# A change to a kernel

A Trainium2 kernel in Tile for eight cores. Each change is traced through the code before it is run; then its result is given, and at the end why.

## The reference

~~~python
import jax, jax.numpy as jnp
from jax import lax
import numpy as np
D_MODEL = 2048
BATCH = 1
SEQ = 512
DEPTH = 1
D_RWKV = D_MODEL // 2
D_POOL = D_MODEL - D_RWKV
HEAD_SIZE = 64
N_HEADS = D_RWKV // HEAD_SIZE
DECAY_LORA = 64
ICLR_LORA = 64
VRES_LORA = 32
POOL_WINDOWS = (2, 4, 8, 16)
N_POOL_GROUPS = len(POOL_WINDOWS)
POOL_GROUP_DIM = D_POOL // N_POOL_GROUPS
D_PLE = 256
N_SHIFT = 3 * D_RWKV + DECAY_LORA + ICLR_LORA
N_IN = N_SHIFT + D_RWKV + 2 * D_POOL
RMS_EPS = 1e-6
GN_EPS = 64e-5
KK_EPS = 1e-12
kernel_name = "hybrid_rwkv7_multiscale_pool_trunk"
def rms_norm(x, g):
    xf = x.astype(jnp.float32)
    y = xf * lax.rsqrt(jnp.mean(xf * xf, axis=-1, keepdims=True) + RMS_EPS)
    return (y * g.astype(jnp.float32)).astype(x.dtype)
def token_shift(s):
    return jnp.pad(s, ((0, 0), (1, 0), (0, 0)))[:, :-1]
def wkv7_scan(r, w, k, v, kk, a):
    B, T, H, N = r.shape
    def step(S, inp):
        r_t, w_t, k_t, v_t, kk_t, a_t = inp
        sa = jnp.einsum('bhvk,bhk->bhv', S, -kk_t)
        S = (S * w_t[:, :, None, :]
             + sa[..., None] * (kk_t * a_t)[:, :, None, :]
             + v_t[..., None] * k_t[:, :, None, :])
        y_t = jnp.einsum('bhvk,bhk->bhv', S, r_t)
        return S, y_t
    xs = tuple(jnp.moveaxis(t, 1, 0) for t in (r, w, k, v, kk, a))
    S0 = jnp.zeros((B, H, N, N), jnp.float32)
    _, ys = lax.scan(step, S0, xs)
    return jnp.moveaxis(ys, 0, 1)
def head_group_norm(y, w, b):
    B, T, H, N = y.shape
    mean = jnp.mean(y, axis=-1, keepdims=True)
    var = jnp.mean(jnp.square(y - mean), axis=-1, keepdims=True)
    yn = (y - mean) * lax.rsqrt(var + GN_EPS)
    return yn.reshape(B, T, H * N) * w.astype(jnp.float32) + b.astype(jnp.float32)
def causal_multiscale_pool(u):
    B, T, _ = u.shape
    ug = u.astype(jnp.float32).reshape(B, T, N_POOL_GROUPS, POOL_GROUP_DIM)
    c = jnp.cumsum(ug, axis=1)
    pos = jnp.arange(1, T + 1, dtype=jnp.float32)
    means = []
    for g, win in enumerate(POOL_WINDOWS):
        cg = c[:, :, g]
        prev = jnp.pad(cg, ((0, 0), (win, 0), (0, 0)))[:, :T]
        cnt = jnp.minimum(pos, jnp.float32(win))
        means.append((cg - prev) / cnt[None, :, None])
    mean = jnp.stack(means, axis=2)
    return mean - ug
def setup_float32(seed: int = 0) -> dict:
    key = jax.random.key(0)
    ks = jax.random.split(key, 24)
    f32 = jnp.float32
    nrm = lambda k, s, sc: jax.random.normal(k, s, f32) * sc
    L = DEPTH
    return {
        "x": nrm(ks[0], (BATCH, SEQ, D_MODEL), 1.0),
        "p": nrm(ks[1], (DEPTH, BATCH, SEQ, D_PLE), 1.0),
        "norm_g": 1.0 + nrm(ks[2], (L, D_MODEL), 0.02),
        "w_in": nrm(ks[3], (L, D_MODEL, N_IN), D_MODEL ** -0.5),
        "mu": jax.random.uniform(ks[4], (L, N_SHIFT), f32),
        "w0": jax.random.uniform(ks[5], (L, D_RWKV), f32, minval=-6.0, maxval=1.0),
        "w_up": nrm(ks[6], (L, DECAY_LORA, D_RWKV), 0.1 * DECAY_LORA ** -0.5),
        "a0": nrm(ks[7], (L, D_RWKV), 0.1),
        "a_up": nrm(ks[8], (L, ICLR_LORA, D_RWKV), 0.1 * ICLR_LORA ** -0.5),
        "v0": nrm(ks[9], (L - 1, D_RWKV), 0.1),
        "v_down": nrm(ks[10], (L - 1, D_RWKV, VRES_LORA), D_RWKV ** -0.5),
        "v_up": nrm(ks[11], (L - 1, VRES_LORA, D_RWKV), 0.5 * VRES_LORA ** -0.5),
        "k_k": 0.85 + nrm(ks[12], (L, D_RWKV), 0.02),
        "k_a": 1.0 + nrm(ks[13], (L, D_RWKV), 0.02),
        "r_k": nrm(ks[14], (L, N_HEADS, HEAD_SIZE), 0.1),
        "ln_w": 1.0 + nrm(ks[15], (L, D_RWKV), 0.02),
        "ln_b": nrm(ks[16], (L, D_RWKV), 0.01),
        "w_pool": nrm(ks[17], (L, N_POOL_GROUPS, POOL_GROUP_DIM, POOL_GROUP_DIM), POOL_GROUP_DIM ** -0.5),
        "pool_scale": 0.5 + nrm(ks[18], (L, D_POOL), 0.05),
        "w_out": nrm(ks[19], (L, D_MODEL, D_MODEL), D_MODEL ** -0.5),
        "w_ple": nrm(ks[20], (L, D_PLE, D_MODEL), D_PLE ** -0.5),
        "w_pg": nrm(ks[21], (L, D_MODEL, D_MODEL), D_MODEL ** -0.5),
        "b_pg": nrm(ks[22], (L, D_MODEL), 0.01),
        "final_g": 1.0 + nrm(ks[23], (D_MODEL,), 0.02),
    }
def reference_float32(x, p, norm_g, w_in, mu, w0, w_up, a0, a_up, v0, v_down, v_up, k_k, k_a, r_k,
              ln_w, ln_b, w_pool, pool_scale, w_out, w_ple, w_pg, b_pg, final_g):
    B, T, _ = x.shape
    dt = x.dtype
    f32 = jnp.float32
    v_first = None
    o1 = D_RWKV
    o2 = 2 * D_RWKV
    o3 = 3 * D_RWKV
    o4 = o3 + DECAY_LORA
    for i in range(DEPTH):
        h = rms_norm(x, norm_g[i])
        z = jnp.einsum('btd,dn->btn', h, w_in[i])
        zs = z[..., :N_SHIFT]
        g_rwkv = z[..., N_SHIFT:N_SHIFT + D_RWKV]
        u = z[..., N_SHIFT + D_RWKV:N_SHIFT + D_RWKV + D_POOL]
        g_pool = z[..., N_SHIFT + D_RWKV + D_POOL:]
        zs = zs + (token_shift(zs) - zs) * mu[i]
        r = zs[..., :o1]
        k = zs[..., o1:o2]
        v = zs[..., o2:o3]
        wd = zs[..., o3:o4]
        ad = zs[..., o4:]
        w_loglog = -jax.nn.softplus(-(w0[i] + jnp.tanh(wd) @ w_up[i])) - 0.5
        decay = jnp.exp(-jnp.exp(w_loglog.astype(f32)))
        a = jax.nn.sigmoid(a0[i] + ad @ a_up[i])
        if i == 0:
            v_first = v
        else:
            nu = jax.nn.sigmoid(v0[i - 1] + (v @ v_down[i - 1]) @ v_up[i - 1])
            v = v + (v_first - v) * nu
        kk = (k * k_k[i]).astype(f32).reshape(B, T, N_HEADS, HEAD_SIZE)
        kk = kk / jnp.maximum(jnp.linalg.norm(kk, axis=-1, keepdims=True), KK_EPS)
        k = k * (1.0 + (a - 1.0) * k_a[i])
        rh = r.astype(f32).reshape(B, T, N_HEADS, HEAD_SIZE)
        kh = k.astype(f32).reshape(B, T, N_HEADS, HEAD_SIZE)
        vh = v.astype(f32).reshape(B, T, N_HEADS, HEAD_SIZE)
        ah = a.astype(f32).reshape(B, T, N_HEADS, HEAD_SIZE)
        wh = decay.reshape(B, T, N_HEADS, HEAD_SIZE)
        y = wkv7_scan(rh, wh, kh, vh, kk, ah)
        y = head_group_norm(y, ln_w[i], ln_b[i])
        bonus = jnp.sum(rh * kh * r_k[i].astype(f32), axis=-1, keepdims=True) * vh
        y_rwkv = (y + bonus.reshape(B, T, D_RWKV)).astype(dt) * jax.nn.silu(g_rwkv)
        d = causal_multiscale_pool(u).astype(dt)
        y_pool = jnp.einsum('btgc,gcd->btgd', d, w_pool[i]).reshape(B, T, D_POOL)
        y_pool = y_pool * pool_scale[i] * jax.nn.silu(g_pool)
        y_mix = jnp.concatenate([y_rwkv, y_pool], axis=-1)
        x = x + jnp.einsum('btc,cd->btd', y_mix, w_out[i])
        gate = jax.nn.sigmoid(jnp.einsum('btd,de->bte', x, w_pg[i]) + b_pg[i])
        x = x + gate * jnp.einsum('btq,qd->btd', p[i], w_ple[i])
    return rms_norm(x, final_g)
_drawn_inputs = setup_float32
def setup_float32(seed=0):
    import zlib
    import numpy as np
    out = dict(_drawn_inputs(seed))
    spreads = {}
    factors = {'norm_g': 3.573,
     'w_up': 52.104,
     'a0': 3.607,
     'a_up': 3.809,
     'k_k': 200.0,
     'k_a': 7.509,
     'ln_w': 64.0,
     'ln_b': 200.0,
     'pool_scale': 21.985,
     'b_pg': 200.0,
     'final_g': 23.773,
     'p': 8.0,
     'w_ple': 8.0,
     'w_pg': 8.0}
    for name, (base, spread) in spreads.items():
        noise = np.random.default_rng([zlib.crc32(name.encode()), seed]).standard_normal(out[name].shape)
        drawn = base * np.exp(spread * noise) if base else spread * noise
        out[name] = __import__('jax').numpy.asarray(drawn.astype(out[name].dtype))
    for name, factor in factors.items():
        out[name] = (out[name] * factor).astype(out[name].dtype)
    return out
def setup_inputs():
    return {k: jnp.asarray(v).astype(jnp.bfloat16) for k, v in setup_float32(0).items()}
def reference(**inputs):
    out = reference_float32(**{k: v.astype(jnp.float32) for k, v in inputs.items()})
    return jax.tree.map(lambda v: v.astype(jnp.bfloat16), out)
~~~

## The kernel

This version passes the check below. Parts that the changes do not touch are left out, as marked.

~~~python
import math
import ml_dtypes
import numpy as np
import concourse.bass as bass
from concourse import mybir
BF = mybir.dt.bfloat16
F32 = mybir.dt.float32
ACT = mybir.ActivationFunctionType
ALU = mybir.AluOpType
C8 = ("core_a", "core_b", "hbm")
SYNC = mybir.DependencyInfo(mybir.DependencyClass.Sync, mybir.DependencyReason.DATA)
def input_shard_spec():
# ... lines 13 to 32 left out
LEVELS = (2, 4, 8, 16, 32)
def _consts():
    i = np.arange(128)
    row, col = i[:, None], i[None, :]
# ... lines 37 to 67 left out
def kernel(tc, ins, outs):
    nc = tc.nc
    V, S, G, P, Y = nc.vector, nc.scalar, nc.gpsimd, nc.tensor, nc.sync
    off, cst_np = _consts()
    ncst = cst_np.shape[1]
    cst_d = nc.inline_tensor(cst_np)
    band_d = nc.inline_tensor(_bands())
    out = outs[0]
    w_in = ins["w_in"][0].rearrange("(a p) n -> p a n", p=128)
# ... lines 77 to 79 left out
    ) as ps:
        def T(shape, dt, name):
            return sb.tile(shape, dt, name=name)
        def zt(name):
            return ps.tile([128, 512], F32, name=name, tag="z", bufs=2)
        def at(name):
            return ps.tile([128, 512], F32, name=name, tag="a", bufs=3)
        def trt(name):
# ... lines 88 to 105 stand in the diff
                sem = next(sem_iter)
# ... lines 107 to 136 stand in the diff
            pi = {n: i for i, n in enumerate(names)}
            for i, base in enumerate((0, 1024, 2048)):
                Y.dma_start(out=prow[i : i + 1, :], in_=ins["mu"][0:1, bass.ds(pid * 128 + base, 128)])
            G.dma_start(out=prow[3:4, :], in_=ins["mu"][0:1, 3072:3200])
# ... lines 141 to 146 stand in the diff
            G.memset(aup[0:64, :], 0.0)
            G.dma_start(out=wup[0:64, :], in_=ins["w_up"][0])
            G.dma_start(out=aup[64:128, :], in_=ins["a_up"][0])
# ... lines 150 to 228 stand in the diff
            V.tensor_copy(out=pc[:, 0:12], in_=pp[:, 0:12])
            def col(n):
                return pc[:, pi[n] : pi[n] + 1]
            pd = T([128, 16], F32, "pd")
            V.tensor_scalar(out=pd[:, 0:4], in0=pc[:, 0:4], scalar1=-1.0, scalar2=1.0, op0=ALU.mult, op1=ALU.add)
            V.tensor_scalar(out=pd[:, 4:6], in0=pc[:, 4:6], scalar1=0.5, scalar2=None, op0=ALU.mult)
            V.tensor_scalar(out=pd[:, 6:7], in0=col("k_a"), scalar1=0.5, scalar2=None, op0=ALU.mult)
# ... lines 236 to 247 left out
            S.copy(out=pT[:].rearrange("p a t -> p (a t)"), in_=ptp[:, 0:128])
            def zmm(acc, w, low=False):
                for kk in range(16):
                    if low and kk:
                        for k0 in range(kk - 1, kk + kk // 15):
                            P.matmul(
                                acc[:, 0:1], lhsT=w[:, KT[k0], :], rhs=hlg[:, 0, k0 : k0 + 1], start=False, stop=False
# ... lines 255 to 279 stand in the diff
            S.activation(out=rn[:], in_=rn[:], func=ACT.Ln, scale=65536.0)
            S.activation(out=rn[:], in_=rn[:], func=ACT.Exp, scale=-0.5, bias=lnb[:])
            kkn = T([128, 512], BF, "kkn")
            V.scalar_tensor_tensor(out=kkn[:], in0=k_s[:], scalar=col("k_k"), in1=rn[:], op0=ALU.mult, op1=ALU.mult)
            lz = at("lz")
            for kk in range(16):
                if kk == 15:
                    for k0 in range(16):
# ... lines 288 to 294 stand in the diff
            lzf = lzg[:].rearrange("p r t -> p (r t)")
            lt1 = wk.tile([128, 512], F32, name="lt1", tag="t1")
            V.tensor_scalar(out=lt1[:], in0=lzf, scalar1=pd[:, 3:4], scalar2=None, op0=ALU.mult)
            V.scalar_tensor_tensor(
                out=lt1[:, 1:512], in0=lzf[:, 0:511], scalar=pc[:, 3:4], in1=lt1[:, 1:512], op0=ALU.mult, op1=ALU.add
# ... lines 300 to 313 left out
            f0 = T([128, 1], F32, "f0")
            S.activation(out=f0[:], in_=pa0[:, 0:1], func=ACT.Tanh, scale=0.5, bias=pd[:, 5:6])
            V.tensor_scalar(out=f0[:], in0=f0[:], scalar1=pd[:, 6:7], scalar2=pd[:, 7:8], op0=ALU.mult, op1=ALU.add)
            V.tensor_scalar(out=f0[:], in0=f0[:], scalar1=k0f[:], scalar2=None, op0=ALU.mult)
            th = wk.tile([128, 512], F32, name="th", tag="th")
            S.activation(out=th[:], in_=pw[:], func=ACT.Tanh, scale=0.5, bias=pd[:, 4:5])
            V.tensor_scalar(out=th[:], in0=th[:], scalar1=1.0, scalar2=None, op0=ALU.add)
# ... lines 321 to 327 stand in the diff
            )
            eP = T([128, 8, 65], F32, "eP")
            G.memset(eP[:, :, 0:1], 1.0)
            sc3 = sc[:].rearrange("p (c t) -> p c t", c=8)
            S.activation(out=eP[:, :, 1:65], in_=sc3, func=ACT.Exp, scale=-CS)
            eN = T([128, 512], F32, "eN")
            S.activation(out=eN[:], in_=sc[:], func=ACT.Exp, scale=CS)
# ... lines 335 to 349 left out
            V.tensor_tensor(
                out=al[:], in0=kkn[:].rearrange("p (c t) -> p c t", c=8), in1=eP[:, :, 0:64], op=ALU.mult
# ... lines 352 to 365 stand in the diff
            )
            ar = T([128, 4, 2, 2, 128], BF, "ar")
            G.memset(ar[:], 0.0)
            for h in range(2):
                hs = slice(h * 64, h * 64 + 64)
                V.tensor_copy(out=ar[hs, :, h, 0, :], in_=al[hs].rearrange("p (w c) t -> p w (c t)", w=4))
                V.tensor_copy(out=ar[hs, :, h, 1, :], in_=rt[hs].rearrange("p (w c) t -> p w (c t)", w=4))
            rkm = T([128, 512], BF, "rkm")
# ... lines 374 to 380 stand in the diff
            V.tensor_tensor(out=bv[:], in0=bon[:], in1=v_s[:], op=ALU.mult)
            V.tensor_scalar(out=bv[:], in0=bv[:], scalar1=col("ln_b"), scalar2=None, op0=ALU.add)
            b_tc = T([128, 4, 2, 128], BF, "b_tc")
            k_tc = T([128, 4, 2, 128], BF, "k_tc")
            G.memset(b_tc[:], 0.0)
            G.memset(k_tc[:], 0.0)
# ... lines 387 to 392 left out
            for src, dst in ((bt, b_tc), (kt_, k_tc)):
# ... lines 394 to 396 left out
                for c in range(2):
                    cs = slice(c * 64, c * 64 + 64)
# ... lines 399 to 416 left out
            def mask(n):
                return C(n).unsqueeze(1).broadcast_to([128, 4, 128])
            R1 = T([128, 2, 4, 128], BF, "R1")
            Z = T([128, 2, 4, 128], BF, "Z")
            X = T([128, 2, 4, 128], BF, "X")
            H = T([128, 2, 4, 128], BF, "H")
# ... lines 423 to 429 stand in the diff
                    m2 = lambda n: C(n).unsqueeze(1).broadcast_to([128, 2, 128])
                    gb_ = at("gb_")
# ... lines 432 to 439 left out
                    gk_ = at("gk_")
# ... lines 441 to 445 left out
                    g4 = gk_[:].rearrange("p (h a t) -> p h a t", h=2, a=2)
# ... lines 447 to 453 stand in the diff
                xt_ = trt("xt_")
                for b in range(4):
                    P.transpose(xt_[:, b * 128 : (b + 1) * 128], Z[:, hf, b], C("ident"))
                S.copy(out=X[:, hf], in_=blocks(xt_[:, 0:512]))
                av = at("av")
                for b in range(4):
                    w, h = 2 * hf + b // 2, b % 2
                    P.matmul(
                        av[:, b * 64 : (b + 1) * 64], lhsT=ak[:, hf, b], rhs=vt[:, w, h], start=True, stop=True
                    )
                S.copy(
# ... lines 465 to 472 stand in the diff
                    V.tensor_tensor(out=H[:, hf], in0=blocks(lx[:]), in1=mask("h%d" % s), op=ALU.mult)
                    zn = at("zn")
                    for b in range(4):
                        P.matmul(zn[:, b * 128 : (b + 1) * 128], lhsT=H[:, hf, b], rhs=Z[:, hf, b], start=True, stop=True)
                    if s != LEVELS[-1]:
                        xn = at("xn")
                        for b in range(4):
                            P.matmul(
                                xn[:, b * 128 : (b + 1) * 128], lhsT=Z[:, hf, b], rhs=H[:, hf, b], start=True, stop=True
                            )
                        S.copy(out=X[:, hf], in_=blocks(xn[:]))
                    V.tensor_copy(out=Z[:, hf], in_=blocks(zn[:]))
            Qp = T([128, 4, 3, 64], BF, "Qp")
# ... lines 486 to 492 stand in the diff
                    P.matmul(
                        wu[:, b * 128 : (b + 1) * 128], lhsT=Z[:, hf, b],
# ... lines 495 to 497 left out
                S.mul(out=wz[:, 2 * hf : 2 * hf + 2, 0::3, :], in_=w5[:, :, :, 0, :], mul=-1.0)
                S.mul(out=wp[:, 2 * hf : 2 * hf + 2], in_=w5[:, :, :, 0, :], mul=-1.0)
# ... lines 500 to 514 left out
                mp = at("mp")
                for b in range(4):
                    w, c = 2 * hf + b // 2, b % 2
                    P.matmul(mp[:, b * 128 : (b + 1) * 128], lhsT=C("ident"), rhs=C("ident"), start=True, stop=False)
                    P.matmul(
                        mp[:, b * 128 : (b + 1) * 128], lhsT=wp[:, w].rearrange("p h f -> p (h f)"), rhs=b_tc[:, w, c],
# ... lines 521 to 575 stand in the diff
                    P.matmul(cp[:], lhsT=k_tc[:, w, ci], rhs=vt[:, w].rearrange("p h f -> p (h f)"), start=False, stop=(c == 0))
                    if c:
                        P.matmul(cp[:], lhsT=Mt[:, c], rhs=ST[:, c], start=False, stop=True)
                    V.scalar_tensor_tensor(
                        out=ST[:, c + 1], in0=cp[:], scalar=eP[:, c, 64:65], in1=C("ones"), op0=ALU.mult, op1=ALU.mult
# ... lines 581 to 586 left out
                for h in range(2):
                    o_ = yps[:, h * 64 : h * 64 + 64]
# ... lines 589 to 594 left out
                ws = slice(w * 128, (w + 1) * 128)
# ... lines 596 to 609 left out
                ytp = trt("ytp")
                P.transpose(ytp[:, 0:128], yn[:], C("ident"))
                rg = wk.tile([128, 128], F32, name="rg", tag="rg")
                V.scalar_tensor_tensor(
                    out=rg[:], in0=ytp[:, 0:128], scalar=col("ln_w"), in1=bv[:, ws], op0=ALU.mult, op1=ALU.add
                )
# ... lines 616 to 663 stand in the diff
                    out=gt[:], in0=gt[:], scalar=1.0, in1=ple[:, w, :], op0=ALU.add, op1=ALU.mult
# ... lines 665 to 679 stand in the diff
~~~

## The check

Each version is built for the chip and then run in the instruction-level simulator with its race detector on. The run must end, and the outputs must be finite and agree with the reference within bounds. A version can fail by a data race, a semaphore race, a deadlock, NaN or inf, wrong values, a read of memory that it has not written, or a refusal by the build. The simulator fills memory that was never written with NaN and refuses most reads of bytes that still belong to an earlier tile. Tile gives a tile its slot at its first write; tiles of one tag take their slots in the order in which the code first writes them, while other ready work may be reordered; a deadlock over slots is found when the kernel is built. The race detector takes semaphore waits and drains, with what follows from them, as order. Queue order serves between TensorE's matmuls and transposes, except in the row-tile case below; on another engine it does not order a compute instruction's write after an earlier compute instruction's read, whatever the distance. It also counts as data races, when nothing orders them, two engines on one PSUM bank and 32-partition quadrant, reads included; two matmuls from different row tiles of one tiling mode into one bank and quadrant; and two Pool instructions in which different Q7 cores both read or both write the same 16 partitions, the cores being counted from each operand's start partition. A wait on an engine's compute instruction covers its earlier compute instructions. Most reads of SBUF or PSUM bytes last written under another tensor's name are refused, padding included.

## Change 1, to the kernel above

~~~diff
--- before.py
+++ after.py
@@ -88,18 +88,20 @@
             return ps.tile([128, 1024], BF, name=name, tag="t", bufs=1)
         hg = T([128, 16, 512], BF, "hg")
         lzg = T([128, 8, 64], F32, "lzg")
+        rsg = T([128, 8, 64], F32, "rsg")
         pTg = T([128, 2, 512], BF, "pTg")
         xo = T([128, 2, 512], BF, "xo")
-        yg = T([128, 16, 512], BF, "yg")
-        ygp, ygr = yg[:, 0:8, :], yg[:, 8:16, :]
-        xg = hg[:].rearrange("p (r a) t -> p r a t", a=2)
-        fing = yg[:].rearrange("p (w b) (c f) -> p w (b c) f", w=4, c=2)
-        ssg = T([128, 4, 8], F32, "ssg")
+        ygr = T([128, 4, 8, 128], BF, "ygr")
+        yd = T([128, 18 * 512], BF, "yd")
+        ygp = yd[:, 0:4096].rearrange("p (r t) -> p r t", r=8)
+        dg = yd[:, 4096:].rearrange("p (r t) -> p r t", r=10)
+        fing = yd[:, 0:8256].rearrange("p (w r f) -> p w r f", w=4, r=8)
+        xg = hg[:].rearrange("p a t -> p (a t)").rearrange("p (w r a t) -> p w r a t", w=4, r=8, a=2)
         hlg = T([128, 8, 16], BF, "hlg")
         with tc.collective(
             replica_groups=[list(range(8))],
-            shared_outs=[t[:] for t in (hg, lzg, pTg, xo, yg, ssg, hlg)],
-            sems=16,
+            shared_outs=[t[:] for t in (hg, lzg, rsg, pTg, xo, ygr, yd, hlg)],
+            sems=24,
         ) as cc:
             sem_iter = iter(cc.sems)
             def bcast(dst, src, **kw):
@@ -107,30 +109,26 @@
                 inc = cc.remote_dma_broadcast_einops(dst, src, remote_sem=sem, **kw)
                 cc.wait_inc(sem, inc, acquire=[dst])
             xh = T([128, 1024], BF, "xh")
-            for a in range(2):
-                Y.dma_start(out=xh[a * 64 : (a + 1) * 64, :], in_=ins["x"][0, :, a * 1024 : (a + 1) * 1024])
+            Y.dma_start(out=xh[0:64, :], in_=ins["x"][0, :, 0:1024])
+            S.dma_start(out=xh[64:128, :], in_=ins["x"][0, :, 1024:2048])
             cst = T([128, ncst], BF, "cst")
             S.dma_start(out=cst[:, :128], in_=cst_d[:, :128])
-            gb = T([128, 1024], BF, "gb")
-            for a in range(2):
-                S.dma_start(
-                    out=gb[a * 64 : (a + 1) * 64, :],
-                    in_=ins["norm_g"][0:1, a * 1024 : (a + 1) * 1024].broadcast_to([64, 1024]),
-                )
-            S.dma_start(out=cst[:, 128:], in_=cst_d[:, 128:])
             gbr = T([128, 128], BF, "gbr")
             V.memset(gbr[:], 0.0)
-            G.dma_start(out=gbr[0:16, :], in_=ins["norm_g"][0].rearrange("(k p) -> k p", p=128))
+            S.dma_start(out=gbr[0:16, :], in_=ins["norm_g"][0].rearrange("(k p) -> k p", p=128))
             def C(name, w=128):
                 return cst[:, off[name] : off[name] + w]
-            pid = Y.partition_id()
-            def wload(name, col, n, dep=None):
-                w = sb.tile([128, 16, n], BF, name=name, tag="w%d" % n, bufs=4 if n == 128 else 1)
+            def wload(name, col, n=128, dep=None):
+                w = sb.tile([128, 16, n], BF, name=name, tag="w", bufs=5)
                 d = Y.dma_start(out=w[:], in_=w_in[:, :, bass.ds(col, n)])
                 if dep is not None:
                     tc.add_manual_dep(d.ins, dep.ins.name, SYNC, reason="after h is ready")
                 return w
-            w_k = wload("w_k", pid * 128 + 1024, 128)
+            w_l = sb.tile([128, 16, 128], BF, name="w_l", tag="w", bufs=5)
+            Y.dma_start(out=w_l[:], in_=w_in[:, :, 3072:3200])
+            pid = Y.partition_id()
+            pgrp = P.partition_id() >> 1
+            w_k = wload("w_k", pid * 128 + 1024)
             prow = T([128, 128], BF, "prow")
             V.memset(prow[:], 0.0)
             names = ["mu_r", "mu_k", "mu_v", "mu_l", "w0", "a0", "k_k", "k_a", "r_k", "ln_w", "ln_b", "pool_scale"]
@@ -141,6 +139,60 @@
             for n in names[4:]:
                 src = ins[n].rearrange("a b c -> a (b c)") if n == "r_k" else ins[n]
                 G.dma_start(out=prow[pi[n] : pi[n] + 1, :], in_=src[0:1, :])
+            KT = [(kk // 2) + 8 * (kk % 2) for kk in range(16)]
+            gpp = ps.tile([128, 128], BF, name="gpp", tag="y", bufs=1)
+            P.transpose(gpp[:, 0:128], gbr[:], C("ident"))
+            g0 = T([128, 16], F32, "g0")
+            V.tensor_copy(out=g0[:].rearrange("p (j a) -> p a j", a=2), in_=gpp[:, 0:16].rearrange("p (a j) -> p a j", a=2))
+            hT = T([128, 16, 64], BF, "hT")
+            xp = trt("xp")
+            for j in range(8):
+                P.transpose(xp[:, j * 128 : (j + 1) * 128], xh[:, j * 128 : (j + 1) * 128], C("ident"))
+            xp3 = xp[:].rearrange("p (k t) -> p k t", t=64)
+            for i in range(4):
+                ks = slice(4 * i, 4 * i + 4)
+                last = V.tensor_tensor(
+                    out=hT[:, ks, :], in0=xp3[:, ks, :], in1=g0[:, ks].unsqueeze(2).broadcast_to([128, 4, 64]),
+                    op=ALU.mult,
+                )
+                bcast(
+                    hg[:, ks, :].rearrange("p k (r t) -> p k r t", r=8), hT[:, ks, :], repeat="R p k t -> S p k R t"
+                )
+            h0 = T([128, 16], F32, "h0")
+            h0lo = T([128, 16], BF, "h0lo")
+            V.tensor_tensor(out=h0[:], in0=xp3[:, :, 0], in1=g0[:], op=ALU.mult)
+            V.tensor_tensor(out=h0lo[:], in0=h0[:], in1=hT[:, :, 0], op=ALU.subtract)
+            bcast(hlg[:], h0lo[:], repeat="R p k -> S p R k")
+            S.dma_start(out=cst[:, 128:], in_=cst_d[:, 128:])
+            mhalf = T([128, 4], F32, "mhalf")
+            G.memset(mhalf[:], -0.5)
+            sqj = wk.tile([128, 1024], BF, name="sqj", tag="th")
+            ssx = T([128, 2], F32, "ssx")
+            S.activation(out=sqj[:], in_=xh[:], func=ACT.Square, accum_out=ssx[:, 0:1])
+            pairf = T([128, 128], F32, "pairf")
+            G.tensor_copy(out=pairf[:], in_=C("pair"))
+            e0f = T([128, 1], F32, "e0f")
+            G.tensor_copy(out=e0f[:], in_=C("ident", 1))
+            onesf = T([128, 128], F32, "onesf")
+            G.memset(onesf[:], 1.0)
+            sst = ps.tile([128, 128], F32, name="sst", tag="y", bufs=1)
+            P.matmul(sst[:, 0:1], lhsT=pairf[:], rhs=ssx[:, 0:1], start=True, stop=True)
+            rs = T([128, 1], F32, "rs")
+            V.tensor_scalar(out=rs[:], in0=sst[:, 0:1], scalar1=1.0 / 2048, scalar2=1e-6, op0=ALU.mult, op1=ALU.add)
+            G.tensor_tensor(out=rs[:], in0=rs[:], in1=mhalf[:, 0:1], op=ALU.pow)
+            rsd = T([128, 64], F32, "rsd")
+            V.tensor_scalar(out=rsd[:], in0=C("ident", 64), scalar1=rs[:], scalar2=None, op0=ALU.mult)
+            rsp = ps.tile([128, 128], F32, name="rsp", tag="y", bufs=1)
+            P.matmul(rsp[:, 0:64], lhsT=onesf[:], rhs=rsd[:], start=True, stop=True)
+            rso = T([128, 64], F32, "rso")
+            V.tensor_copy(out=rso[:], in_=rsp[:, 0:64])
+            bcast(rsg[:], rso[:], repeat="R p t -> S p R t")
+            rsf = rsg[:].rearrange("p r t -> p (r t)")
+            w_r = wload("w_r", pid * 128, 128, last)
+            w_v = wload("w_v", pid * 128 + 2048, 128, last)
+            w_g = wload("w_g", pid * 128 + 3200, 128, last)
+            w_u = wload("w_u", pid * 128 + 4224, 128, last)
+            w_gp = wload("w_gp", pid * 128 + 5248, 128, last)
             wup = T([128, 128], BF, "wup")
             aup = T([128, 128], BF, "aup")
             G.memset(wup[64:128, :], 0.0)
@@ -150,79 +202,24 @@
             ph = T([128, 128], BF, "ph")
             for a in range(2):
                 G.dma_start(out=ph[a * 64 : (a + 1) * 64, :], in_=ins["p"][0, 0, :, a * 128 : (a + 1) * 128])
-            mhalf = T([128, 4], F32, "mhalf")
-            G.memset(mhalf[:], -0.5)
-            sqj = T([128, 1024], BF, "sqj")
-            ssx = T([128, 2], F32, "ssx")
-            S.activation(out=sqj[:], in_=xh[:], func=ACT.Square, accum_out=ssx[:, 0:1])
-            pairf = T([128, 128], F32, "pairf")
-            V.tensor_copy(out=pairf[:], in_=C("pair"))
-            sst = at("sst")
-            P.matmul(sst[:, 0:1], lhsT=pairf[:], rhs=ssx[:, 0:1], start=True, stop=True)
-            rs = T([128, 1], F32, "rs")
-            V.tensor_scalar(out=rs[:], in0=sst[:, 0:1], scalar1=1.0 / 2048, scalar2=1e-6, op0=ALU.mult, op1=ALU.add)
-            G.tensor_tensor(out=rs[:], in0=rs[:], in1=mhalf[:, 0:1], op=ALU.pow)
-            hh = T([128, 1024], BF, "hh")
-            V.scalar_tensor_tensor(out=hh[:], in0=xh[:], scalar=rs[:], in1=gb[:], op0=ALU.mult, op1=ALU.mult)
-            hT = T([128, 16, 64], BF, "hT")
-            hp = trt("hp")
-            for j in range(8):
-                P.transpose(hp[:, j * 128 : (j + 1) * 128], hh[:, j * 128 : (j + 1) * 128], C("ident"))
-            for i in range(4):
-                dst = hT[:, 4 * i : 4 * i + 4, :].rearrange("p a t -> p (a t)")
-                src = hp[:, i * 256 : (i + 1) * 256]
-                if i % 2 == 0:
-                    last = V.tensor_copy(out=dst, in_=src)
-                else:
-                    last = S.copy(out=dst, in_=src)
-                bcast(
-                    hg[:, 4 * i : 4 * i + 4, :].rearrange("p k (r t) -> p k r t", r=8),
-                    hT[:, 4 * i : 4 * i + 4, :],
-                    repeat="R p k t -> S p k R t",
-                )
-            r0f = T([128, 128], F32, "r0f")
-            G.tensor_copy(out=r0f[:], in_=C("row0"))
-            rs0 = at("rs0")
-            P.matmul(rs0[:, 0:1], lhsT=r0f[:], rhs=rs[:], start=True, stop=True)
-            h0 = T([128, 16], F32, "h0")
-            h0lo = T([128, 16], BF, "h0lo")
-            xp = trt("xp")
-            for j in range(8):
-                P.transpose(xp[:, j * 128 : (j + 1) * 128], xh[:, j * 128 : (j + 1) * 128], C("ident"))
-            x0 = xp[:].rearrange("p (k t) -> p k t", t=64)[:, :, 0]
-            gpp = ps.tile([128, 128], BF, name="gpp", tag="y", bufs=1)
-            P.transpose(gpp[:, 0:128], gbr[:], C("ident"))
-            rs0s = T([128, 1], F32, "rs0s")
-            V.tensor_copy(out=rs0s[:], in_=rs0[:, 0:1])
-            g0 = T([128, 16], F32, "g0")
-            V.tensor_copy(out=g0[:].rearrange("p (j a) -> p a j", a=2), in_=gpp[:, 0:16].rearrange("p (a j) -> p a j", a=2))
-            V.scalar_tensor_tensor(out=h0[:], in0=x0, scalar=rs0s[:], in1=g0[:], op0=ALU.mult, op1=ALU.mult)
-            V.tensor_tensor(out=h0lo[:], in0=h0[:], in1=hT[:, :, 0], op=ALU.subtract)
-            bcast(hlg[:], h0lo[:], repeat="R p k -> S p R k")
-            KT = [(kk // 2) + 8 * (kk % 2) for kk in range(16)]
-            w_l = wload("w_l", 3072, 128, last)
-            w_r = wload("w_r", pid * 128, 128, last)
-            w_v = wload("w_v", pid * 128 + 2048, 128, last)
-            w_u = wload("w_u", (pid >> 1) * 256 + 4224, 256, last)
-            w_gp = wload("w_gp", pid * 128 + 5248, 128, last)
-            w_g = wload("w_g", pid * 128 + 3200, 128, last)
+            def late(eng, dst, src):
+                d = eng.dma_start(out=dst, in_=src)
+                tc.add_manual_dep(d.ins, last.ins.name, SYNC, reason="after h is ready")
             band = T([128, 3, 128], BF, "band")
-            Y.dma_start(
-                out=band[:].rearrange("p a b -> p (a b)"), in_=band_d[bass.ds((pid >> 1) * 128, 128), :]
-            )
+            late(Y, band[:].rearrange("p a b -> p (a b)"), band_d[bass.ds((pid >> 1) * 128, 128), :])
             wpl = T([128, 2, 128], BF, "wpl")
-            Y.dma_start(out=wpl[:], in_=ins["w_pool"][0, 0].rearrange("(a p) n -> p a n", p=128))
+            late(Y, wpl[:], ins["w_pool"][0, 0].rearrange("(a p) n -> p a n", p=128))
             wo = T([128, 16, 256], BF, "wo")
-            Y.dma_start(out=wo[:], in_=ins["w_out"][0].rearrange("(a p) n -> p a n", p=128))
+            late(Y, wo[:], ins["w_out"][0].rearrange("(a p) n -> p a n", p=128))
             wpg = T([128, 16, 256], BF, "wpg")
-            Y.dma_start(out=wpg[:], in_=ins["w_pg"][0].rearrange("(a p) n -> p a n", p=128))
+            late(Y, wpg[:], ins["w_pg"][0].rearrange("(a p) n -> p a n", p=128))
             wple = T([128, 2, 256], BF, "wple")
-            Y.dma_start(out=wple[:], in_=ins["w_ple"][0].rearrange("(a p) n -> p a n", p=128))
+            late(Y, wple[:], ins["w_ple"][0].rearrange("(a p) n -> p a n", p=128))
             bpg = T([128, 256], BF, "bpg")
             G.memset(bpg[:], 0.0)
-            Y.dma_start(out=bpg[0:1, :], in_=ins["b_pg"][0:1, :])
+            late(Y, bpg[0:1, :], ins["b_pg"][0:1, :])
             fgb = T([128, 256], BF, "fgb")
-            Y.dma_start(out=fgb[:], in_=ins["final_g"][:].unsqueeze(0).broadcast_to([128, 256]))
+            late(Y, fgb[:], ins["final_g"][:].unsqueeze(0).broadcast_to([128, 256]))
             pp = trt("pp")
             P.transpose(pp[:, 0:128], prow[:], C("ident"))
             pc = T([128, 16], F32, "pc")
@@ -255,25 +252,36 @@
                             )
                     P.matmul(acc[:], lhsT=w[:, KT[kk], :], rhs=hg[:, kk, :], start=(kk == 0), stop=(kk == 15))
             def shift(acc, mi, name):
+                zz = wk.tile([128, 513], F32, name="zz_" + name, tag="zz")
                 t1 = wk.tile([128, 512], F32, name="t1_" + name, tag="t1")
                 o = T([128, 512], BF, name)
-                S.activation(out=t1[:], in_=acc, func=ACT.Copy, scale=pd[:, mi : mi + 1])
-                S.activation(out=o[:, 0:1], in_=acc[:, 0:1], func=ACT.Copy, scale=pd[:, mi : mi + 1])
+                G.memset(zz[:, 0:1], 0.0)
+                V.tensor_tensor(out=zz[:, 1:513], in0=acc, in1=rsf, op=ALU.mult)
+                S.activation(out=t1[:], in_=zz[:, 1:513], func=ACT.Copy, scale=pd[:, mi : mi + 1])
                 V.scalar_tensor_tensor(
-                    out=o[:, 1:512], in0=acc[:, 0:511], scalar=pc[:, mi : mi + 1], in1=t1[:, 1:512],
-                    op0=ALU.mult, op1=ALU.add,
-                )
+                    out=o[:], in0=zz[:, 0:512], scalar=pc[:, mi : mi + 1], in1=t1[:], op0=ALU.mult, op1=ALU.add
+                )
+                return o, t1
+            def gate(w, name):
+                acc = zt("z" + name)
+                zmm(acc, w)
+                zz = wk.tile([128, 513], F32, name="zz_" + name, tag="zz")
+                V.tensor_tensor(out=zz[:, 0:512], in0=acc[:], in1=rsf, op=ALU.mult)
+                th_ = wk.tile([128, 512], F32, name="th_" + name, tag="th")
+                S.activation(out=th_[:], in_=zz[:, 0:512], func=ACT.Tanh, scale=0.5)
+                o = T([128, 512], F32, name)
+                V.scalar_tensor_tensor(out=o[:], in0=th_[:], scalar=1.0, in1=zz[:, 0:512], op0=ALU.add, op1=ALU.mult)
                 return o
             zk = zt("zk")
             zmm(zk, w_k, True)
+            k_s, t1 = shift(zk[:], 1, "k_s")
             k0f = T([128, 1], F32, "k0f")
-            V.tensor_scalar(out=k0f[:], in0=zk[:, 0:1], scalar1=pd[:, 1:2], scalar2=None, op0=ALU.mult)
-            k_s = shift(zk[:], 1, "k_s")
+            V.tensor_copy(out=k0f[:], in_=t1[:, 0:1])
             sqk = T([128, 512], BF, "sqk")
             S.activation(out=sqk[:], in_=k_s[:], func=ACT.Square, scale=col("k_k"))
             ssk = at("ssk")
             P.matmul(ssk[:], lhsT=C("ones"), rhs=sqk[:], start=True, stop=True)
-            rn = T([128, 512], F32, "rn")
+            rn = wk.tile([128, 512], F32, name="rn", tag="th")
             lnb = T([128, 1], F32, "lnb")
             G.memset(lnb[:], 8.0 * math.log(2.0))
             V.tensor_scalar(out=rn[:], in0=ssk[:], scalar1=1e-24, scalar2=None, op0=ALU.max)
@@ -288,7 +296,7 @@
                         P.matmul(lz[:, 0:1], lhsT=w_l[:, KT[k0], :], rhs=h0lo[:, k0 : k0 + 1], start=False, stop=False)
                 P.matmul(lz[:, 0:64], lhsT=w_l[:, KT[kk], :], rhs=hT[:, kk, :], start=(kk == 0), stop=(kk == 15))
             lzs = T([128, 64], F32, "lzs")
-            V.tensor_copy(out=lzs[:], in_=lz[:, 0:64])
+            V.tensor_tensor(out=lzs[:], in0=lz[:, 0:64], in1=rso[:], op=ALU.mult)
             bcast(lzg[:], lzs[:], repeat="R p t -> S p R t")
             bcast(xo[:].rearrange("p a (r t) -> p a r t", r=8), xT[:], rearrange="R p S a t -> S p a R t")
             bcast(pTg[:].rearrange("p a (r t) -> p a r t", r=8), pT[:], repeat="R p a t -> S p a R t")
@@ -321,7 +329,7 @@
             smask = T([128, 8, 64], BF, "smask")
             G.memset(smask[:], 1.0)
             G.memset(smask[:, :, 0:1], 0.0)
-            sc = T([128, 512], F32, "sc")
+            sc = wk.tile([128, 512], F32, name="sc", tag="t1")
             V.tensor_tensor_scan(
                 out=sc[:], data0=smask[:].rearrange("p c t -> p (c t)"), data1=th[:], initial=0.0,
                 op0=ALU.mult, op1=ALU.add,
@@ -352,14 +360,14 @@
             )
             zr = zt("zr")
             zmm(zr, w_r, True)
-            V.scalar_tensor_tensor(
-                out=f0[:], in0=zr[:, 0:1], scalar=pd[:, 0:1], in1=f0[:], op0=ALU.mult, op1=ALU.mult
-            )
+            r_s, t1 = shift(zr[:], 0, "r_s")
+            V.tensor_tensor(out=f0[:], in0=t1[:, 0:1], in1=f0[:], op=ALU.mult)
             hsel = T([128, 2], F32, "hsel")
             G.tensor_copy(out=hsel[:], in_=C("ones")[:, 0::64])
             rk0 = ps.tile([128, 128], F32, name="rk0", tag="y", bufs=1)
             P.matmul(rk0[0:1, 0:2], lhsT=f0[:], rhs=hsel[:], start=True, stop=True)
-            r_s = shift(zr[:], 0, "r_s")
+            d0 = T([128, 2], F32, "d0")
+            V.tensor_copy(out=d0[0:1, :], in_=rk0[0:1, 0:2])
             rt = T([128, 8, 64], BF, "rt")
             V.tensor_tensor(
                 out=rt[:], in0=r_s[:].rearrange("p (c t) -> p c t", c=8), in1=eP[:, :, 1:65], op=ALU.mult
@@ -374,7 +382,7 @@
             V.tensor_tensor(out=rkm[:], in0=r_s[:], in1=km[:], op=ALU.mult)
             zv = zt("zv")
             zmm(zv, w_v)
-            v_s = shift(zv[:], 2, "v_s")
+            v_s, t1 = shift(zv[:], 2, "v_s")
             bon = at("bon")
             P.matmul(bon[:], lhsT=rkb[:], rhs=rkm[:], start=True, stop=True)
             bv = T([128, 512], F32, "bv")
@@ -423,7 +431,7 @@
             qb = T([128, 2, 4, 128], BF, "qb")
             ak = T([128, 2, 4, 128], BF, "ak")
             qk = T([128, 2, 4, 128], BF, "qk")
-            for hf in range(2):
+            def gram(hf):
                 for lo in range(2):
                     w = 2 * hf + lo
                     sl = slice(2 * lo, 2 * lo + 2)
@@ -447,7 +455,7 @@
                     V.tensor_tensor(out=ak[:, hf, sl, :], in0=g4[:, :, 0, :], in1=m2("mstrict"), op=ALU.mult)
                     V.tensor_tensor(out=qk[:, hf, sl, :], in0=g4[:, :, 1, :], in1=m2("mincl"), op=ALU.mult)
                 if hf == 0:
-                    V.tensor_copy(out=qk[0:1, 0, 0:2, 0], in_=rk0[0:1, 0:2])
+                    V.tensor_copy(out=qk[0:1, 0, 0:2, 0], in_=d0[0:1, :])
                 V.tensor_tensor(out=Z[:, hf], in0=R1[:, hf], in1=mask("m1"), op=ALU.mult)
                 V.tensor_tensor(out=Z[:, hf], in0=Z[:, hf], in1=mask("ident"), op=ALU.add)
                 V.tensor_tensor(out=R1[:, hf], in0=R1[:, hf], in1=mask("ident"), op=ALU.add)
@@ -465,8 +473,8 @@
                     out=al_tb[:, 2 * hf : 2 * hf + 2, :, 1, :],
                     in_=av[:, 0:256].rearrange("p (w h f) -> p w h f", w=2, h=2),
                 )
-            for s in LEVELS:
-                for hf in range(2):
+            def solve(hf):
+                for s in LEVELS:
                     lx = at("lx")
                     for b in range(4):
                         P.matmul(lx[:, b * 128 : (b + 1) * 128], lhsT=R1[:, hf, b], rhs=X[:, hf, b], start=True, stop=True)
@@ -486,7 +494,7 @@
             G.memset(Qp[:], 0.0)
             Mt = T([128, 8, 128], BF, "Mt")
             rtf = rt[:].rearrange("p c t -> p (c t)")
-            for hf in range(2):
+            def operators(hf):
                 wu = at("wu")
                 for b in range(4):
                     w, h = 2 * hf + b // 2, b % 2
@@ -521,55 +529,12 @@
                         start=False, stop=True,
                     )
                 V.tensor_tensor(out=Mt[:, 4 * hf : 4 * hf + 4, :], in0=blocks(mp[:]), in1=mask("ones"), op=ALU.mult)
-            zg = zt("zg")
-            zmm(zg, w_g)
-            thg = wk.tile([128, 512], F32, name="thg", tag="th")
-            S.activation(out=thg[:], in_=zg[:], func=ACT.Tanh, scale=0.5)
-            sg2 = T([128, 512], F32, "sg2")
-            V.scalar_tensor_tensor(out=sg2[:], in0=thg[:], scalar=1.0, in1=zg[:], op0=ALU.add, op1=ALU.mult)
-            utm = T([128, 4, 256], BF, "utm")
-            for w2 in range(2):
-                zu = zt("zu")
-                for q in range(2):
-                    w = 2 * w2 + q
-                    for kk in range(16):
-                        P.matmul(
-                            zu[:, q * 256 : (q + 1) * 256], lhsT=hg[:, kk, w * 128 : (w + 1) * 128],
-                            rhs=w_u[:, KT[kk], :], start=(kk == 0), stop=(kk == 15),
-                        )
-                S.copy(
-                    out=utm[:, 2 * w2 : 2 * w2 + 2, :].rearrange("p a b -> p (a b)"), in_=zu[:]
-                )
-            zgp = zt("zgp")
-            zmm(zgp, w_gp)
-            thp = wk.tile([128, 512], F32, name="thp", tag="th")
-            S.activation(out=thp[:], in_=zgp[:], func=ACT.Tanh, scale=0.5)
-            sp2 = T([128, 512], F32, "sp2")
-            V.scalar_tensor_tensor(out=sp2[:], in0=thp[:], scalar=1.0, in1=zgp[:], op0=ALU.add, op1=ALU.mult)
-            dT = T([128, 2, 512], BF, "dT")
-            for ct in range(2):
-                dp = zt("dp")
-                cs = slice(ct * 128, ct * 128 + 128)
-                for w in range(4):
-                    o_ = dp[:, w * 128 : (w + 1) * 128]
-                    P.matmul(o_, lhsT=utm[:, w, cs], rhs=band[:, min(w, 1), :], start=True, stop=(w == 0))
-                    if w:
-                        P.matmul(o_, lhsT=utm[:, w - 1, cs], rhs=band[:, 2, :], start=False, stop=True)
-                S.copy(out=dT[:, ct, :], in_=dp[:])
-            yp = zt("yp")
-            for ct in range(2):
-                P.matmul(yp[:], lhsT=wpl[:, ct, :], rhs=dT[:, ct, :], start=(ct == 0), stop=(ct == 1))
-            ypm = T([128, 512], BF, "ypm")
-            V.scalar_tensor_tensor(out=ypm[:], in0=yp[:], scalar=pd[:, 8:9], in1=sp2[:], op0=ALU.mult, op1=ALU.mult)
-            bcast(ygp, ypm[:], repeat="R p t -> S p R t")
             ST = T([128, 8, 128], BF, "ST")
             yrm = T([128, 512], BF, "yrm")
             G.memset(ST[:, 0], 0.0)
-            for w in range(4):
+            def chain(w):
                 hf, lo = w // 2, w % 2
-                for c in (2 * w, 2 * w + 1):
-                    if c == 7:
-                        break
+                for c in (2 * w, 2 * w + 1)[: 1 if w == 3 else 2]:
                     cp = ps.tile([128, 128], F32, name="cp", tag="c", bufs=1)
                     ci = c % 2
                     P.matmul(cp[:], lhsT=b_tc[:, w, ci], rhs=ut[:, w].rearrange("p h f -> p (h f)"), start=True, stop=False)
@@ -616,48 +581,97 @@
                 V.scalar_tensor_tensor(
                     out=yrm[:, ws], in0=rg[:], scalar=0.5, in1=sg2[:, ws], op0=ALU.mult, op1=ALU.mult
                 )
-            bcast(ygr, yrm[:], repeat="R p t -> S p R t")
-            xn = T([128, 2, 512], BF, "xnT")
-            for ct in range(2):
-                cs = slice(ct * 128, ct * 128 + 128)
+                bcast(ygr[:, w], yrm[:, ws], repeat="R p t -> S p R t")
+            def pool_u():
+                utm = T([128, 4, 128], BF, "utm")
+                rcp = ps.tile([128, 128], F32, name="rcp", tag="y", bufs=1)
+                for w in range(4):
+                    P.matmul(
+                        rcp[:, w : w + 1], lhsT=rsf[:, w * 128 : (w + 1) * 128], rhs=e0f[:], start=True, stop=True
+                    )
+                rsc = T([128, 4], F32, "rsc")
+                V.tensor_copy(out=rsc[:], in_=rcp[:, 0:4])
+                zu = zt("zu")
+                for w in range(4):
+                    for kk in range(16):
+                        P.matmul(
+                            zu[:, w * 128 : (w + 1) * 128], lhsT=hg[:, kk, w * 128 : (w + 1) * 128],
+                            rhs=w_u[:, KT[kk], :], start=(kk == 0), stop=(kk == 15),
+                        )
+                for w in range(4):
+                    S.activation(
+                        out=utm[:, w, :], in_=zu[:, w * 128 : (w + 1) * 128], func=ACT.Copy, scale=rsc[:, w : w + 1]
+                    )
+                dT = T([128, 512], BF, "dT")
+                dp = zt("dp")
+                for w in range(4):
+                    o_ = dp[:, w * 128 : (w + 1) * 128]
+                    P.matmul(o_, lhsT=utm[:, w, :], rhs=band[:, min(w, 1), :], start=True, stop=(w == 0))
+                    if w:
+                        P.matmul(o_, lhsT=utm[:, w - 1, :], rhs=band[:, 2, :], start=False, stop=True)
+                S.copy(out=dT[:], in_=dp[:])
+                bcast(dg[:, 0:8, :], dT[:], repeat="R p t -> S p R t")
+            def pool_y(sp2):
+                yp = zt("yp")
+                for ct in range(2):
+                    P.matmul(
+                        yp[:], lhsT=wpl[:, ct, :], rhs=dg[:, bass.ds(pgrp * 2 + ct, 1), :].rearrange("p a t -> p (a t)"),
+                        start=(ct == 0), stop=(ct == 1),
+                    )
+                ypm = T([128, 512], BF, "ypm")
+                V.scalar_tensor_tensor(
+                    out=ypm[:], in0=yp[:], scalar=pd[:, 8:9], in1=sp2[:], op0=ALU.mult, op1=ALU.mult
+                )
+                bcast(ygp, ypm[:], repeat="R p t -> S p R t")
+            xpool = T([128, 2, 512], F32, "xpool")
+            ple = T([128, 4, 256], F32, "ple")
+            def out_pool():
+                for ct in range(2):
+                    acc = zt("oacc")
+                    for k in range(8):
+                        P.matmul(
+                            acc[:], lhsT=wo[:, 8 + k, ct * 128 : ct * 128 + 128], rhs=ygp[:, k, :],
+                            start=(k == 0), stop=(k == 7),
+                        )
+                    V.tensor_tensor(out=xpool[:, ct, :], in0=acc[:], in1=xo[:, ct, :], op=ALU.add)
+            def per_layer():
+                for w2 in range(2):
+                    pps = at("pps")
+                    for q in range(2):
+                        w = 2 * w2 + q
+                        for a in range(2):
+                            P.matmul(
+                                pps[:, q * 256 : (q + 1) * 256], lhsT=pTg[:, a, w * 128 : (w + 1) * 128],
+                                rhs=wple[:, a, :], start=(a == 0), stop=(a == 1),
+                            )
+                    S.mul(out=ple[:, 2 * w2 : 2 * w2 + 2, :].rearrange("p a b -> p (a b)"), in_=pps[:], mul=0.5)
+            xn = T([128, 4, 2, 128], BF, "xnT")
+            xtm = T([128, 4, 256], BF, "xtm")
+            def out_rwkv(w):
                 acc = zt("oacc")
-                for k in range(8):
-                    P.matmul(acc[:], lhsT=wo[:, 8 + k, cs], rhs=ygp[:, k, :], start=(k == 0), stop=False)
-                for k in range(8):
-                    P.matmul(acc[:], lhsT=wo[:, k, cs], rhs=ygr[:, k, :], start=False, stop=(k == 7))
-                V.tensor_tensor(out=xn[:, ct, :], in0=acc[:], in1=xo[:, ct, :], op=ALU.add)
-            bcast(xg, xn[:], repeat="R p a t -> S p R a t")
-            xtm = T([128, 4, 256], F32, "xtm")
-            xtp = trt("xtp")
-            for w in range(4):
                 for ct in range(2):
-                    i = w * 2 + ct
-                    P.transpose(
-                        xtp[:, i * 128 : (i + 1) * 128], xn[:, ct, w * 128 : (w + 1) * 128], C("ident")
-                    )
-            S.copy(out=xtm[:].rearrange("p a b -> p (a b)"), in_=xtp[:])
-            ple = T([128, 4, 256], F32, "ple")
-            for w2 in range(2):
-                pps = at("pps")
-                for q in range(2):
-                    w = 2 * w2 + q
-                    for a in range(2):
+                    for k in range(8):
                         P.matmul(
-                            pps[:, q * 256 : (q + 1) * 256], lhsT=pTg[:, a, w * 128 : (w + 1) * 128],
-                            rhs=wple[:, a, :], start=(a == 0), stop=(a == 1),
+                            acc[:, ct * 128 : ct * 128 + 128], lhsT=wo[:, k, ct * 128 : ct * 128 + 128],
+                            rhs=ygr[:, w, k, :], start=(k == 0), stop=(k == 7),
                         )
-                S.mul(out=ple[:, 2 * w2 : 2 * w2 + 2, :].rearrange("p a b -> p (a b)"), in_=pps[:], mul=0.5)
-            fo = T([128, 4, 256], BF, "fo")
-            sso = T([128, 4], F32, "sso")
-            for w in range(4):
+                V.tensor_tensor(
+                    out=xn[:, w], in0=acc[:, 0:256].rearrange("p (c t) -> p c t", c=2),
+                    in1=xpool[:, :, w * 128 : (w + 1) * 128], op=ALU.add,
+                )
+                bcast(xg[:, w], xn[:, w], repeat="R p a t -> S p R a t")
+                xtp = trt("xtp")
+                for ct in range(2):
+                    P.transpose(xtp[:, ct * 128 : (ct + 1) * 128], xn[:, w, ct, :], C("ident"))
+                S.copy(out=xtm[:, w, :], in_=xtp[:, 0:256])
+            fo = T([128, 4, 258], BF, "fo")
+            fof = fo[:].rearrange("p w f -> p (w f)").bitcast(F32).rearrange("p (w f) -> p w f", w=4)
+            def gate_ple(w):
                 acc = zt("gacc")
                 a_ = acc[:, 0:256]
                 P.matmul(a_, lhsT=C("row0"), rhs=bpg[:], start=True, stop=False)
                 for kt in range(16):
-                    P.matmul(
-                        a_, lhsT=xg[:, kt // 2, kt % 2, w * 128 : (w + 1) * 128], rhs=wpg[:, kt, :],
-                        start=False, stop=(kt == 15),
-                    )
+                    P.matmul(a_, lhsT=xg[:, w, kt // 2, kt % 2, :], rhs=wpg[:, kt, :], start=False, stop=(kt == 15))
                 gt = wk.tile([128, 256], F32, name="gt", tag="gt")
                 S.activation(out=gt[:], in_=a_, func=ACT.Tanh, scale=0.5)
                 V.scalar_tensor_tensor(
@@ -665,15 +679,38 @@
                 )
                 V.tensor_tensor(out=gt[:], in0=gt[:], in1=xtm[:, w, :], op=ALU.add)
                 jk = wk.tile([128, 256], BF, name="jk", tag="jk")
-                S.activation(out=jk[:], in_=gt[:], func=ACT.Square, accum_out=sso[:, w : w + 1])
-                V.tensor_tensor(out=fo[:, w, :], in0=gt[:], in1=fgb[:], op=ALU.mult)
+                S.activation(out=jk[:], in_=gt[:], func=ACT.Square, accum_out=fof[:, w, 128:129])
+                V.tensor_tensor(out=fo[:, w, 0:256], in0=gt[:], in1=fgb[:], op=ALU.mult)
                 bcast(fing[:, w], fo[:, w], repeat="R p f -> S p R f")
-            bcast(ssg[:].rearrange("p w r -> p r w"), sso[:], repeat="R p w -> S p R w")
-            st = T([128, 4], F32, "st")
-            V.tensor_reduce(out=st[:], in_=ssg[:], axis=mybir.AxisListType.X, op=ALU.add)
-            V.tensor_scalar(out=st[:], in0=st[:], scalar1=1.0 / 2048, scalar2=1e-6, op0=ALU.mult, op1=ALU.add)
-            G.tensor_tensor(out=st[:], in0=st[:], in1=mhalf[:], op=ALU.pow)
+            ssf = yd[:, 0:8256].bitcast(F32).rearrange("p (w r f) -> p w r f", w=4, r=8)
+            def finish(w):
+                st = wk.tile([128, 1], F32, name="st", tag="st")
+                V.tensor_reduce(out=st[:], in_=ssf[:, w, :, 128], axis=mybir.AxisListType.X, op=ALU.add)
+                V.tensor_scalar(out=st[:], in0=st[:], scalar1=1.0 / 2048, scalar2=1e-6, op0=ALU.mult, op1=ALU.add)
+                G.tensor_tensor(out=st[:], in0=st[:], in1=mhalf[:, 0:1], op=ALU.pow)
+                fw = fing[:, w, :, 0:256]
+                V.tensor_scalar(out=fw, in0=fw, scalar1=st[:], scalar2=None, op0=ALU.mult)
+                (Y if w % 2 == 0 else S).dma_start(
+                    out=out[0, w * 128 : (w + 1) * 128, :].rearrange("t (r f) -> t r f", r=8), in_=fw
+                )
+            sg2 = gate(w_g, "sg2")
+            gram(0)
+            solve(0)
+            operators(0)
+            chain(0)
+            chain(1)
+            gram(1)
+            solve(1)
+            operators(1)
+            chain(2)
+            chain(3)
+            pool_u()
+            sp2 = gate(w_gp, "sp2")
+            pool_y(sp2)
+            out_pool()
+            per_layer()
             for w in range(4):
-                src = fing[:, w].rearrange("p r f -> p (r f)")
-                V.tensor_scalar(out=src, in0=src, scalar1=st[:, w : w + 1], scalar2=None, op0=ALU.mult)
-                (Y if w % 2 == 0 else S).dma_start(out=out[0, w * 128 : (w + 1) * 128, :], in_=src)
+                out_rwkv(w)
+            for w in range(4):
+                gate_ple(w)
+                finish(w)
~~~

### Trace

1. Hunks in order.
- Shared tiles: `rsg` is added, `ygr` becomes its own tile, `yd` holds 9216 bf16 viewed as `ygp`, `dg` and `fing`; `xg` re-views `hg` by window; `sems` 16 to 24.
- Head: `hT` becomes x·g without the row scale; `rs` is computed beside it and broadcast to `rsg`; all weights share tag `w`, `bufs=5`; `gpp`, `sst`, `rsp` use PSUM tag `y`; late loads go through `late`.
- `shift`, `gate`, `lzs`: multiply by `rsf` or `rso`; new tag `zz`; `rn` and `sc` move to wk tags.
- `rk0` is copied early to `d0`.
- Window loops become `gram`, `solve`, `operators`, `chain`; `ygr`, `xg` and `fing` go out per window.
- Pool branch: each core does 128 channels and exchanges `dg`, read at a register index on TensorE.
- Tail: the sum of squares rides in columns 256:258 of `fo`.

2. Semaphores. Before: 4 for `hg`, then `hlg`, `lzg`, `xo`, `pTg`, `ygp`, `ygr`, `xg`, 4 for `fing`, and `ssg`. That is 16, equal to the old `sems=16`, so no unprinted broadcast exists. After: 4 + `hlg` + `rsg` + 3 + `dg` + `ygp` + 4 `ygr` + 4 `xg` + 4 `fing` = 23, under 24. Each takes a fresh `next(sem_iter)`, so no wait can be met by another broadcast's increments.

3. Layout of the head. Transposing block j of `xh` puts channel a·1024+j·128+p at column a·64+t, so k = 2j+a, which agrees with `KT` and with `g0` viewed `"p (j a) -> p a j"`. In the printed lines only V reads the `xp` bank. `h0lo` is the residual of the same unscaled product, and `zmm` adds it to column 0 before the multiplication by `rsf`, so the scale commutes. For `lz` the scale is `rso`, for this core's own 64 tokens.

4. Does `rso` hold the right numbers? `rs[p]` uses `pairf`, which sums the two channel halves. `rsd` is ident's first 64 columns times `rs`; rows 64 and up are zero. `onesf` transposed times `rsd` gives `rs[t]` on every partition. `rsg[p, r, t]` flattened is token r·64+t, the order of `hg`'s `(r t)`. `e0f` is ident's column 0, so `rcp[t, w]` = `rsf[0, w*128+t]`, a token column, as the `utm` layout needs. All operands are F32 in SBUF with PSUM outputs.

5. `shift`: column 0 of `zz` is zero by `G.memset(zz[:, 0:1], 0.0)` and 1:513 hold z. `o[t]` = `zz[t]`·mu + (1−mu)·z[t], and at t=0 the first term vanishes. `t1[:, 0:1]` is the former `k0f` expression and the former r factor. `gate` writes 0:512 and reads 0:512 only; column 512 is not read. The slot has two first-phase writers, G and V; Tile places their waits after release of the previous `zz`, whose readers are S and V.

6. Weight slots. Write order: `w_l`, `w_k`, `w_r`, `w_v`, `w_g`, `w_u`, `w_gp`, seven tiles over five slots. `w_u` needs one slot back, `w_gp` another. `w_l` is last read by `lz`, `w_k` by `zk`; neither needs a Y load issued after `w_u`: `prow`'s mu rows are earlier on Y, and `ph`, `wup`, `aup` are on G. No cycle.

7. wk tags. `th`: `sqj`, `rn`, `th`, then the gates' `th_`; `rn` ends with `kkn` before `th` is written in the printed code. `t1`: k's t1, `lt1`, `sc`, r's t1, v's t1; `sc` is read by `eP` and `eN` before `zr`. Lines 335 to 349 and wk's `bufs` are left out; nothing printed holds an older tile past a newer one that its own release needs, so even one slot would advance.

8. PSUM tags. `y` is written `gpp`, `sst`, `rsp`, `pa0`, `rk0`, whatever `chain` uses, `rcp`. Formerly `rk0` was held until `gram`; now `d0` frees it at once. `t`: `xt_`, `ytp` twice, `xt_`, `ytp` twice, `xtp`; each is copied out before the next. Tags z 2, a 3, t 1, y 1, c 1 make 8 banks. Groups within `zu` or `oacc` finish before the next `start=True` in the same bank, so the Trainium skill's PSUM page rule that `first_mm` clears bits, not data, does no harm.

9. Call order. `chain(0)` and `chain(1)` read `Mt[:, 1..3]`, written by `operators(0)`. `chain(1)` writes `ST[:, 4]`, which `chain(2)` reads. The slice gives (6,) for w=3, the old `break` at 7. `sg2` is bound before the first `chain` call. `xn` inside `solve` is local, and the outer `xn` is separate.

10. Pool branch. Core r loads u columns r·128+4224. Group g owns cores 2g and 2g+1, and `pgrp * 2 + ct` ranges 0 to 7, inside the written rows 0:8 of `dg`. `wpl[:, ct]` takes channels ct·128 on, matching core 2g+ct. The matmul's moving operand has a register offset along the free dimension, its register loaded on P itself; partition start stays 0.

11. Can a peer's `xg[:, 0]` overwrite `hg` while this core still reads it? The peer sends `xn` only after `xpool` (all eight `ygp`) and `ygr[:, 0]` (all eight). This core's `ypm` follows `sp2`, hence the `w_gp` matmuls; its `dg` send follows `zu`, and the peer's `pool_y` waits for the whole `dg` broadcast. Its `yrm` follows `sg2`, r, k and v. Each reader of `hg` (k, r, v, g, u, gp) has thus finished along a chain of waits. `lz` reads `hT` instead.

12. Can a peer's `fing` overwrite `ygp` or `dg` early? `fing[0]` covers elements 0 to 2063, `fing[1]` 2064 to 4127, touching `dg` row 0, and `fing[3]` ends at 8255 of 9216. A peer sends `fing[w]` after `gate_ple(w)`, which needs `xg[:, w]` from all cores. This core's `xn[:, w]` reads `xpool` in both `ct`, so both `out_pool` groups have read `ygp`; and `ygp` from this core came after its `dg` reads. The order closes for w=0 already, the earliest.

13. Bitcast columns. Row w of `fo` starts at 516w bytes, and float 128 is bf16 elements 256 and 257, 4-byte aligned. S writes it through `accum_out`, V writes 0:256, so the 258 sent are all written. `ssf[:, w, :, 128]` is 8 floats per partition at the matching place in `yd`; the same tile's name owns the bytes. `finish` rescales 0:256 in place, and peers' later windows touch other bytes.

14. Tail arithmetic. `xg[:, w]` is 8·2·128 = 2048 elements, four of them fill `hg`; kt = 2r+a matches `wpg`. `xtm` in bf16 holds values that already were bf16. The out DMA splits 2048 as r 8 by f 256.

15. Space. `yd` and `ygr` add 10240 bytes over `yg`; `gb`, `hh`, `sqj`, `rn`, `sc` give back 10240 and the weights 4096; `utm`, `dT`, `xtm` give 4096; `xpool`, `rsg`, `zz` and small tiles add about 10 to 12 KiB. Growth is small and the full total cannot be formed.

16. Weighing. No fault was found. The riskiest accesses are the remote `xg` writes over `hg`, closed by the `dg`, `ygp` and `ygr` waits before `xn`, and the `fing` writes over `ygp` and `dg`, closed by `gate_ple`'s need of every core's `xg`. Residual doubt lies in the register-indexed matmul operand and left-out wk lines. The forecast is that the version passes.

Verdict before the run: it passes the check (chance of passing: 77 in 100).

### Result

The version produced NaN or inf.

~~~text
concourse.bass_interp.WorkerFailure: Worker process crashed during simulation: 2 (exit code 1), 3 (exit code 1), 5 (exit code 1), 6 (exit code 1), 7 (exit code 1), 8 (exit code 1)
Worker 2 raised bass_rust.NonfiniteError: fo_539 has 1 nan elements, 0.0030281007751937986%
(The other workers' errors are in this exception's `raised`, and on stderr.)
~~~

## Trying a fix

Worker 2's message counts one NaN in `fo_539`, 0.003028 percent. One in 33024 gives that figure, and 33024 is 128 times 258, so the operand is a whole `fo[:, w]`, likely the source of `bcast(fing[:, w], fo[:, w], ...)`. The change made `accum_out=fof[:, w, 128:129]` store an F32 sum in columns 256:258 and sends them as bf16. Column 256 is the float's low half: mantissa bits, which read as a bf16 NaN whenever its exponent bits are all ones and its fraction is not zero. Step 13 checked only the bytes. A repair that still sends both columns as bf16 must put finite bf16 values in them. A rounded sum and its residual, as `h0lo` does for `h0`, keep the row and broadcast. No other printed line bitcasts.

~~~diff
--- before.py
+++ after.py
@@ -666,5 +666,5 @@
                 S.copy(out=xtm[:, w, :], in_=xtp[:, 0:256])
             fo = T([128, 4, 258], BF, "fo")
-            fof = fo[:].rearrange("p w f -> p (w f)").bitcast(F32).rearrange("p (w f) -> p w f", w=4)
+            sso = T([128, 4], F32, "sso")
             def gate_ple(w):
                 acc = zt("gacc")
@@ -680,11 +680,16 @@
                 V.tensor_tensor(out=gt[:], in0=gt[:], in1=xtm[:, w, :], op=ALU.add)
                 jk = wk.tile([128, 256], BF, name="jk", tag="jk")
-                S.activation(out=jk[:], in_=gt[:], func=ACT.Square, accum_out=fof[:, w, 128:129])
+                S.activation(out=jk[:], in_=gt[:], func=ACT.Square, accum_out=sso[:, w : w + 1])
+                V.tensor_copy(out=fo[:, w, 256:257], in_=sso[:, w : w + 1])
+                V.tensor_tensor(
+                    out=fo[:, w, 257:258], in0=sso[:, w : w + 1], in1=fo[:, w, 256:257], op=ALU.subtract
+                )
                 V.tensor_tensor(out=fo[:, w, 0:256], in0=gt[:], in1=fgb[:], op=ALU.mult)
                 bcast(fing[:, w], fo[:, w], repeat="R p f -> S p R f")
-            ssf = yd[:, 0:8256].bitcast(F32).rearrange("p (w r f) -> p w r f", w=4, r=8)
             def finish(w):
                 st = wk.tile([128, 1], F32, name="st", tag="st")
-                V.tensor_reduce(out=st[:], in_=ssf[:, w, :, 128], axis=mybir.AxisListType.X, op=ALU.add)
+                s8 = wk.tile([128, 8], F32, name="s8", tag="s8")
+                V.tensor_reduce(out=s8[:], in_=fing[:, w, :, 256:258], axis=mybir.AxisListType.X, op=ALU.add)
+                V.tensor_reduce(out=st[:], in_=s8[:], axis=mybir.AxisListType.X, op=ALU.add)
                 V.tensor_scalar(out=st[:], in0=st[:], scalar1=1.0 / 2048, scalar2=1e-6, op0=ALU.mult, op1=ALU.add)
                 G.tensor_tensor(out=st[:], in0=st[:], in1=mhalf[:, 0:1], op=ALU.pow)
~~~

Both extra columns now hold ordinary finite bf16 numbers, and their sum keeps about 16 bits of each core's sum of squares, ample for a bf16 output. The broadcast count, `fing` layout and 258 columns stay. The new tiles `sso` and `s8` add 32 bytes, with padding, and 32 bytes per wk buffer. The risks are a nearly full SBUF and a fault later in the tail, which the NaN stop could have hidden. Both look small. Chance of passing: 86 in 100.

The patched version passed the check.

The run confirms that finite bf16 halves end the NaN report; it was not made on a chip. The patch takes the NaN patterns out of the bf16 operand, which is what the check reported, for one tile and one tag more, two V instructions and a second reduce per window, and a few low bits of each sum. The cause's "No other printed line bitcasts" is false: `ssf` came from `yd[:, 0:8256].bitcast(F32)`, an fp32 view of bf16 storage, which the patch removes.

## Why change 1 failed

The check judges an operand's values in the dtype in which it is read, so a finite fp32 is no protection once a bf16 access covers its halves. Before the change `sso` was an F32 tile of its own, sent to the F32 `ssg`, and `fo` held only bf16 results.

On a chip the push is a bf16-to-bf16 byte copy and `finish` reads the sum as F32, so only the checker objects.

The trace in hindsight. Step 13 failed. It argued "V writes 0:256, so the 258 sent are all written", checking alignment, ownership and coverage. It assumed that written bytes are acceptable bytes, and never asked what the two fp32 halves are worth in the dtype of the operand that reads them. The check's list of failures includes "NaN or inf". With 254 NaN patterns in 65536, 128 rows, four windows and eight cores give about 16 expected NaN elements if the low bits are taken as random, so one was nearly certain.

Step 16 repeated the miss by placing the doubt in the register-indexed operand. Step 8's list for tag `t` omits `xp` and `pp`, among others, without effect on its bank count. Step 15's 10 to 12 KiB depends on the unprinted `bufs` of `wk`, so it was an estimate. The counts in steps 2 and 12 (23 semaphores, a last `fing` element of 8255) recount correctly, and the patched version, which keeps both, passed.

To carry over. When a change packs an fp32 value into a bf16 tile through `bitcast`, check every access that reads those bytes as bf16: the low half can be a NaN pattern, and the simulator judges it in the operand's dtype. A bf16 rounding of the value with its bf16 residual does not have this problem.
